# A change to a kernel

A Trainium2 kernel in Tile. Each change is traced through the code before it is run; then its result is given, and at the end why.

## The inputs

From the reference program:

~~~python
D_MODEL = 1024
BATCH = 1
SEQ = 256
DEPTH = 2
MIX_A = D_MODEL // 2
RET_HEADS = 4
RET_HEAD_DIM = (D_MODEL - MIX_A) // RET_HEADS
RET_WIDTH = RET_HEADS * RET_HEAD_DIM
IN_COLS = 2 * MIX_A + 4 * RET_WIDTH
CONV_WIDTH = 31
RET_CHUNK = 128
ROPE_BASE = 10000.0
S5_GROUP = 16
S5_GROUPS = D_MODEL // S5_GROUP
S5_STATE = 64
D_FF = 4 * D_MODEL
N_EVEN = (DEPTH + 1) // 2
N_ODD = DEPTH // 2
EPS = 1e-6
DEPTH_2 = 1
MEM_LEN = 256
GLA_HEADS = 4
GLA_DK = 64
GLA_DV = 128
GLA_RANK = 16
GLA_TAU = 16.0
GLA_CHUNK = 64
GLA_QK = GLA_HEADS * GLA_DK
GLA_V = GLA_HEADS * GLA_DV
FOX_HEADS = 4
FOX_HD = 128
FOX_W = FOX_HEADS * FOX_HD
FOX_BLOCK = 128
MEM_HEADS = 4
MEM_HD = 128
MEM_W = MEM_HEADS * MEM_HD
N_BRANCH = 3
BRANCH_W = 512
D_FF_2 = -(-8 * D_MODEL // (3 * 256)) * 256
IN_SIZES = (GLA_QK, GLA_QK, GLA_V, GLA_V, GLA_RANK,
            FOX_W, FOX_W, FOX_W, FOX_HEADS,
            MEM_W,
            N_BRANCH * D_MODEL)
IN_WIDTH = sum(IN_SIZES)
def setup_inputs(seed=0):
    out = dict(first_inputs(seed))
    for name, value in second_inputs(seed + 1).items():
        if name != "x":
            out[name + "_2"] = value
    return out
def setup_inputs(seed=0):
    import zlib
    import numpy as np
    out = dict(_drawn_inputs(seed))
    spreads = {}
    factors = {'conv_b': 8.0,
     'cln_g': 5.587,
     'cln_b': 8.0,
     's5_lam_re': 64.0,
     'g_mix_2': 3.464,
     'b_gla_a_2': 3.838,
     'g_gla_out_2': 8.0,
     'b_fox_f_2': 5.384,
     'g_fox_q_2': 8.0,
     'g_fox_k_2': 23.315,
     'g_mem_2': 8.0,
     'g_mem_q_2': 8.0,
     'g_mem_k_2': 8.0,
     'b_gate_2': 2.913,
     'g_ffn_2': 11.907}
    for name, (base, spread) in spreads.items():
        noise = np.random.default_rng([zlib.crc32(name.encode()), seed]).standard_normal(out[name].shape)
        drawn = base * np.exp(spread * noise) if base else spread * noise
        out[name] = jnp.asarray(drawn.astype(out[name].dtype))
    for name, factor in factors.items():
        out[name] = (out[name] * factor).astype(out[name].dtype)
    return out
~~~

## The kernel

This version passes the check below. Parts that the changes do not touch are left out, as marked.

~~~python
import math
from contextlib import ExitStack, contextmanager
import numpy as np
import concourse.bass as bass
from concourse import mybir
F32 = mybir.dt.float32
F32R = mybir.dt.float32r
U8 = mybir.dt.uint8
I32 = mybir.dt.int32
AF = mybir.ActivationFunctionType
ALU = mybir.AluOpType
MT = bass.MemoryType
T = 256
EPS = 1e-6
# ... lines 15 to 23 left out
def layout(v):
# ... lines 25 to 30 stand in the diff
    fox = np.zeros((128, 1), np.float32)
    fox[32:36, 0] = f(v["b_fox_f_2"])[0]
    vec = [cols(v["norm_g"]), cols(v["ada_b"]), cols(v["conv_b"]), cols(v["cln_g"]), cols(v["cln_b"]), cols(v["s5_d"]),
           cols(v["norm_f"]), cols(v["g_mix_2"]), cols(v["g_gla_out_2"]), cols(v["b_gla_a_2"]), cols(v["g_fox_q_2"]),
           cols(v["g_fox_k_2"]), cols(v["g_mem_2"]), cols(v["g_mem_q_2"]), cols(v["g_mem_k_2"]), cols(v["b_gate_2"]),
           cols(v["g_ffn_2"]), fox, cols(v["c"]),
# ... lines 37 to 44 stand in the diff
    d["w_out"] = dense(f(v["w_out"])[0], 512)
# ... lines 46 to 65 stand in the diff
    bc = []
    for r in ("re", "im"):
        b = f(v["s5_b_" + r])[0].reshape(2, 4, 16, 64, 16)
# ... lines 69 to 76 left out
    half = 64
# ... lines 78 to 86 left out
    ident = np.eye(128)
# ... lines 88 to 97 left out
class Fill:
    def __init__(self, *gens):
        self.gens = list(gens)
# ... lines 101 to 113 left out
    def drain(self, left=0):
        while len(self.gens) > left:
            for _ in self.gens.pop(0):
# ... lines 117 to 142 stand in the diff
        self.n = 0
# ... lines 144 to 150 left out
        self.tsteps, self.tj = (0, 1, 2, 2, 2), (2, 2, 2, 2)
        self.sq_tags = ("q2",) * 4
# ... lines 153 to 156 left out
        self.s4 = 4
        self.rates = (1.25, 0.375, (0, 0, 0), 0.25, (0, 0))
# ... lines 159 to 170 left out
        self.pc_tag = self.pb_tag = "at"
# ... lines 172 to 176 left out
    def each(fn, args):
        for a in args:
            fn(*a)
            yield
# ... lines 181 to 204 left out
    def held_at(self, ends):
        bb = self.nc.cur_bb.bb
        info = mybir.DependencyInfo(mybir.DependencyClass.NoSync, mybir.DependencyReason.DATA)
        m = len(bb.instructions)
        yield
        for i in list(bb.instructions)[m:]:
            if i.engine in ends:
                self.tc.add_manual_dep(i, ends[i.engine], info)
    def pinned(self, fill):
# ... lines 214 to 217 left out
        fill.drain()
# ... lines 219 to 221 left out
    def behind(self, fill, n=None):
        DVE = mybir.EngineType.DVE
        self.after(fill, self.rate if n is None else n, DVE, self.last(DVE))
    def q(self, what):
        return getattr(self.nc, self.queue.get(what, "sync"))
    def name(self, p):
        self.n += 1
        return f"{p}{self.n}"
    def sb(self, shape, dt=F32, tag=None):
        n = int(np.prod(shape[1:])) * (1 if dt == U8 else 4)
        tag = tag or ("s8" if n > 4096 else "s4" if n > 2048 else "s2" if n > 1024 else "s1" if n > 256 else "s0")
        return self.pools[tag].tile(shape, dt, name=self.name(tag), tag=tag)
    def ps(self, tag="at"):
        return self.psum[tag].tile([128, 512], F32, name=self.name(tag), tag=tag)
    def keep(self, shape, name, dt=F32):
        return self.cpool.tile(shape, dt, name=name)
    def load(self, src, kn, n):
        w = self.wr.tile([128, 2048], F32, name=self.name("w"), tag="w")[:, :kn * n].rearrange("p (k n) -> p k n", n=n)
        self.nc.sync.dma_start(w, src)
        return w
    def split(self, w, kn, n):
        hi = self.wh.tile([128, 2048], F32R, name=self.name("hi"), tag="hi")[:, :kn * n].rearrange("p (k n) -> p k n", n=n)
        lo = self.wh.tile([128, 2048], F32R, name=self.name("lo"), tag="lo")[:, :kn * n].rearrange("p (k n) -> p k n", n=n)
        m = kn // self.nsplit if kn % self.nsplit == 0 else kn
        for k in range(0, kn, m):
            self.hilo(hi[:, k:k + m], lo[:, k:k + m], w[:, k:k + m])
        return hi, lo
    def piece(self, name, j, k0=0, kn=8, n=256):
        src = self.I[name][j][:, k0:k0 + kn, :]
        return self.split(self.load(src, kn, n), kn, n)
    def hilo(self, hi, lo, h):
        self.nc.scalar.activation(hi, h, AF.Copy)
        self.nc.vector.tensor_tensor(lo, h, hi.bitcast(F32), op=ALU.subtract)
    def mm3(self, ps, sh, sl, mh, ml, start, stop):
        mm = self.nc.tensor.matmul
        mm(ps, sh, mh, start=start, stop=False, skip_group_check=True)
        mm(ps, sh, ml, start=False, stop=False, skip_group_check=True)
        mm(ps, sl, mh, start=False, stop=stop, skip_group_check=True)
    def lin(self, ps, W, act, ks, start=True, stop=True, cols=(0, 1)):
        for n, (k, ka) in enumerate(ks):
            for ci, c in enumerate(cols):
# ... lines 263 to 274 stand in the diff
        ve.tensor_scalar(g.bitcast(I32), v.bitcast(I32), -0.5, 1597463007.0, op0=ALU.mult, op1=ALU.add)
        for n in range(3):
            ve.scalar_tensor_tensor(t, v, -0.5, g, op0=ALU.mult, op1=ALU.mult)
            ve.tensor_tensor(t, t, g, op=ALU.mult)
            o = out if n == 2 and out is not None else g
            ve.scalar_tensor_tensor(o, t, 1.5, g, op0=ALU.add, op1=ALU.mult)
        return o
    def rsqrt_eps(self, ms, out=None):
# ... lines 283 to 324 stand in the diff
        nc.sync.dma_start(self.vec, self.I["vec"])
        self.ident = self.keep([128, 128], "ident")
# ... lines 327 to 333 stand in the diff
        c = self.col("c", 0, 8)
        t = self.sb([128, 8])
        nc.scalar.activation(t, c, AF.Tanh, scale=0.5)
# ... lines 337 to 343 left out
        ps = self.ps("fa")[:, 0:256]
# ... lines 345 to 376 left out
    def modv(self, l, which):
        return self.mod[l][:, 8 * which:8 * which + 8]
    def modg(self, l, which, norm):
        g = self.keep([128, 8], self.name("modg"))
# ... lines 381 to 390 stand in the diff
        with ExitStack() as es:
            for t, b in bufs.items():
                self.pools[t] = es.enter_context(self.tc.tile_pool(name=self.name("phase"), bufs=b, reuse_waits="tile"))
            yield
        self.pools = old
    def pair(self, tag="mm"):
        return self.ps(tag).rearrange("p (c t) -> p c t", c=2)
    def mixer0(self, x, h, fill, need, after_conv, each):
        nc = self.nc
        piece = self.piece
        def step_piece(*a):
            self.np = getattr(self, "np", 0) + 1
            if self.np > self.nofill:
                fill.step(self.rate)
            return piece(*a)
        K8 = [(k, k) for k in range(8)]
# ... lines 407 to 418 left out
        acc = self.sb([128, 4, T])
# ... lines 420 to 441 left out
        for s in range(2):
            dst = self.sb([128, 4, T])
            for j in range(2):
# ... lines 445 to 452 left out
                nc.vector.tensor_tensor(dst[:, 2 * j:2 * j + 2], t1, t2, op=ALU.add)
# ... lines 454 to 463 stand in the diff
            G = self.sb([128, 2, 2, T])
            nc.sync.dma_start(G, self.I["const"][:, C_G + 1024 * j:C_G + 1024 * j + 1024].rearrange("p (h m t) -> p h m t", h=2, m=2))
            po = self.pair("at")
# ... lines 467 to 475 left out
            sq, o = self.sb([128, 2, T], tag="q2"), self.sb([128, 2, T])
# ... lines 477 to 480 left out
        for j in range(2):
# ... lines 482 to 488 left out
            pb = self.spread(ms[j]).rearrange("p (a t) -> p a t", a=2)
# ... lines 490 to 502 stand in the diff
        for ch in range(4):
            nc.tensor.matmul(mu, self.inv512, acc[:, ch], start=ch == 0, stop=ch == 3)
        xc = acc
# ... lines 506 to 510 left out
                sq = self.sb([128, 2, T], tag="q2")
# ... lines 512 to 520 left out
        for ch in range(4):
# ... lines 522 to 526 left out
            self.hilo(ah[:, ch], al[:, ch], t)
        need()
# ... lines 529 to 542 stand in the diff
            hid[q] = hh, hl
            for j in range(2):
                ps = self.pair()
                self.lin(ps, self.piece(f"fc1_{l}", 2 * q + j), h, K8)
                r = self.sb([128, 2, T])
                nc.scalar.activation(r, ps, AF.Relu)
                if (2 * q + j) % 4 in self.sq_act[l]:
                    nc.scalar.activation(r, r, AF.Square)
                else:
                    nc.vector.tensor_tensor(r, r, r, op=ALU.mult)
                self.hilo(hh[:, 2 * j:2 * j + 2], hl[:, 2 * j:2 * j + 2], r)
                self.behind(fill)
                if l == 0:
                    self.paced(self.tsteps[3] if q else self.tsteps[4])
# ... lines 557 to 570 stand in the diff
        fc1(0)
        for q in range(8):
            if q < 7:
                fc1(q + 1)
            fc2(q)
    def tiny(self, shape=(128, 64), dt=F32):
        self.nt = getattr(self, "nt", 0) + 1
        return self.prep.tile(list(shape), dt, name=f"tiny{self.nt}")
# ... lines 579 to 584 left out
        tt = eng.tensor_tensor
        tt(t[0], a[0], b[0], op=ALU.mult)
        tt(t[1], a[1], b[1], op=ALU.mult)
        tt(o[0], t[0], t[1], op=ALU.subtract)
        tt(t[0], a[0], b[1], op=ALU.mult)
        tt(t[1], a[1], b[0], op=ALU.mult)
        tt(o[1], t[0], t[1], op=ALU.add)
# ... lines 592 to 617 left out
        nc, I, v = self.nc, self.I, self.nc.vector
# ... lines 619 to 642 left out
        c2 = float(np.float32(2 * math.pi - c1))
# ... lines 644 to 658 left out
        den, f, nr = self.early("ea"), [self.early(), self.early()], self.early("eb")
# ... lines 660 to 665 left out
        v.tensor_tensor(n, nr, lr, op=ALU.mult)
# ... lines 667 to 670 left out
        v.tensor_tensor(a, nr, li, op=ALU.mult)
# ... lines 672 to 709 left out
        bufs = {"V": 2, "bc": 3}.get(tag, 1)
# ... lines 711 to 763 left out
            pk = self.ps("fp")
# ... lines 765 to 786 left out
                pt = self.ps("fp")
# ... lines 788 to 797 left out
    def paced(self, n):
        ET = mybir.EngineType
        bb = self.nc.cur_bb.bb
        info = mybir.DependencyInfo(mybir.DependencyClass.NoSync, mybir.DependencyReason.DATA)
        ends = {e: self.last(e) for e in self.pins}
        if self.pin_sp:
            ends[ET.SP] = self.last(ET.SP)
        m = len(bb.instructions)
        self.tables.step(n)
        for i in list(bb.instructions)[m:]:
            if i.engine in ends:
                self.tc.add_manual_dep(i, ends[i.engine], info)
    def s5(self, x, u, fill, need, between, each, l=1):
        nc, v = self.nc, self.nc.vector
        H2 = self.sb([128, 16, 8, 16])
        for ih in range(2):
# ... lines 814 to 833 left out
        Y = self.sb([128, 8, 16, 16])
# ... lines 835 to 856 left out
        tt = v.tensor_tensor
        mt = []
# ... lines 859 to 877 left out
            pX = self.ps("mm").rearrange("p (i r d q) -> p i r d q", i=2, r=2, d=2)
# ... lines 879 to 895 left out
            t = [self.sb([128, 2, 8, 32], tag="q2") for _ in range(2)]
# ... lines 897 to 922 left out
        def finish(ih):
# ... lines 924 to 926 left out
            for t2 in range(2):
                po = self.ps("mm").rearrange("p (t e j) -> p t e j", t=4, e=4)
                for t in range(4):
                    src = Y[:, 4 * t2 + t, 8 * ih:8 * ih + 8].rearrange("p i c -> p (i c)")
                    nc.tensor.transpose(po[:, t].rearrange("p e j -> p (e j)"), src, self.ident)
                for e in range(4):
                    ut = u[:, ih, 4 * t2:4 * t2 + 4, e]
# ... lines 934 to 940 stand in the diff
# ... lines 941 to 959 left out
        between()
# ... lines 961 to 998 stand in the diff
            ps = self.pair()
            self.lin(ps, self.piece(name, j), h, [(k, k) for k in range(8)])
            d = dst[:, 2 * n:2 * n + 2]
            sq = self.sb([128, 2, T], tag="q2")
# ... lines 1003 to 1016 left out
        ms = self.ps(self.pc_tag)[:, 0:4]
# ... lines 1018 to 1024 left out
        sq = self.sb([128, 2, T], tag="q2")
# ... lines 1026 to 1031 left out
        nc.scalar.activation(t, t, AF.Tanh, scale=0.5)
        nc.scalar.activation(t, t, AF.Ln, scale=0.5, bias=self.half[0:z.shape[0], 0:1])
        nc.vector.scalar_tensor_tensor(out, z, 0.0, t, op0=ALU.min, op1=ALU.add)
    def memory(self):
        nc = self.nc
# ... lines 1037 to 1044 stand in the diff
            nc.scalar.activation(hh[:, c], m[:, c], AF.Copy, scale=g[:, c:c + 1])
            nc.vector.scalar_tensor_tensor(hl[:, c], m[:, c], g[:, c:c + 1], hh[:, c].bitcast(F32), op0=ALU.mult, op1=ALU.subtract)
        yield
# ... lines 1048 to 1078 stand in the diff
        tt = v.tensor_tensor
        K8 = [(k, k) for k in range(8)]
        rb2 = rb[:, None, :].to_broadcast([128, 2, T])
# ... lines 1082 to 1109 left out
        fill = Fill(self.each(gate, [(i, j) for i in range(3) for j in range(4)]))
        ps = self.ps()[:, :T]
        W = self.piece("w_small", 0, n=128)
# ... lines 1113 to 1119 left out
        pa = self.pair("at")
# ... lines 1121 to 1131 left out
        nc.scalar.activation(en, cm, AF.Exp, scale=-1.0)
# ... lines 1133 to 1136 left out
        tt(er, ep, rb2, op=ALU.mult)
        tt(en, en, rb2, op=ALU.mult)
        tt(eo, eo, rb2, op=ALU.mult)
# ... lines 1140 to 1144 left out
        nc.scalar.copy(cq, pc[:, 0:8].rearrange("p (b h) -> p b h", b=2))
        ncum = self.sb([4, T])
# ... lines 1147 to 1153 stand in the diff
            self.lin(pg, self.piece("w_in2", 4 + c), h, K8)
# ... lines 1155 to 1159 left out
        ps = self.pair()
        self.lin(ps, self.piece("w_in2", 0), h, K8)
        v.scalar_tensor_tensor(qi, ps, 0.125, er, op0=ALU.mult, op1=ALU.mult)
        ps = self.pair()
        self.lin(ps, self.piece("w_in2", 1), h, K8)
        tt(ki, ps, en, op=ALU.mult)
        tt(ko, ps, eo, op=ALU.mult)
# ... lines 1167 to 1218 left out
        fq, fk, fv = self.sb([128, 4, T]), self.sb([128, 4, T]), self.sb([128, 2, 512])
        rq = self.keep([128, 8, 2], "rq")
        A = self.sb([128, 4, 384])
        for g in range(2):
# ... lines 1223 to 1225 left out
            for a in range(2):
                hd = 2 * g + a
                for b, (o, nk) in enumerate(((0, 128), (128, 256))):
# ... lines 1229 to 1235 stand in the diff
            L = self.sb([128, 2, T])[:, :].rearrange("p a t -> p (a t)")
            for b, (o, nk) in enumerate(((0, 128), (128, 256))):
# ... lines 1238 to 1260 left out
        mk, mv = self.mk, self.mv
# ... lines 1262 to 1291 left out
        fill.drain()
        self.mark("b2.branch")
        mh, ml = self.sb([128, 8, T], F32R, "h"), self.sb([128, 8, T], F32R, "h")
        for n, i in enumerate((0, 1, 2)):
            for j in range(2):
                W = self.piece("w_br", i * 2 + j, kn=4, n=512)
                for c2 in range(2):
# ... lines 1299 to 1302 left out
                    if n:
# ... lines 1304 to 1325 stand in the diff
            hid[q] = hh, hl
            for j in range(nj):
# ... lines 1328 to 1334 left out
                tt(t, t, pu, op=ALU.mult)
# ... lines 1336 to 1349 stand in the diff
                up(q + 1)
            down(q)
    def build(self, stop=None):
        nc = self.nc
        with ExitStack() as es:
# ... lines 1355 to 1357 left out
            self.psum = {t: pool("ps" + t, b, space=MT.PSUM) for t, b in (("mm", 2), ("at", 4), ("fa", 1), ("fp", 1))}
            self.pools = {t: pool(t, b) for t, b in (("h", 2), ("s2", self.n2), ("q2", self.nq), ("s1", self.n1), ("s0", 12))}
# ... lines 1360 to 1366 stand in the diff
            if self.lam_first:
# ... lines 1368 to 1385 left out
            Fill(self.ada(0, 1), self.ada(0, 0)).drain()
            order = [(0, k) for k in (2, 3, 4, 5)] + [(1, k) for k in range(6)]
            ada = Fill(*((self.ada_v if (l, k) in self.onv else self.ada)(l, k) for l, k in order))
            need = lambda l, k: ada.drain(len(order) - 1 - order.index((l, k)))
            self.rate = self.rates[0]
            with self.phase(s4=self.m4, ap=1, cv=self.ncv):
                self.mark("norm0")
# ... lines 1393 to 1402 stand in the diff
            self.tables.gens.append(self.s5_turns())
            with self.phase(s4=4):
                self.mark("norm0f")
# ... lines 1406 to 1416 stand in the diff
            self.rate = self.rates[2]
            with self.phase(s8=4):
# ... lines 1419 to 1421 left out
                def between():
# ... lines 1423 to 1426 left out
                    ACT = mybir.EngineType.Activation
# ... lines 1428 to 1442 stand in the diff
                    self.after(mem, self.memat[1], mybir.EngineType.PE, glu_end)
                h = self.normed(x, r, self.modg(1, 4, 1), self.modv(1, 3))
                if not self.mempace:
                    self.after(mem, self.memat[1], mybir.EngineType.PE, glu_end)
# ... lines 1447 to 1485 stand in the diff
    from concourse.bass_utils import run_bass_kernel_spmd
# ... lines 1487 to 1495 stand in the diff
~~~

## The check

Each version is built for the chip and then run in the instruction-level simulator with its race detector on. The run must end, and the outputs must be finite and agree with the reference within bounds. A version can fail by a data race, a semaphore race, a deadlock, NaN or inf, wrong values, a read of memory that it has not written, or a refusal by the build. The simulator fills memory that was never written with NaN and refuses most reads of bytes that still belong to an earlier tile. Tile gives a tile its slot at its first write; tiles of one tag take their slots in the order in which the code first writes them, while other ready work may be reordered; a deadlock over slots is found when the kernel is built.

## Change 1, to the kernel above

~~~diff
--- before.py
+++ after.py
@@ -25,6 +25,7 @@
     f = lambda a: np.asarray(a)
     con = np.ascontiguousarray
     cols = lambda a: f(a).reshape(-1, 128).T
+    tokens = lambda a: con(a.reshape(2, 128, 1024).transpose(1, 0, 2))
     def dense(w, nc=256):
         K, N = w.shape
         return con(w.reshape(K // 128, 128, N // nc, nc).transpose(2, 1, 0, 3))
@@ -37,8 +38,10 @@
            f(v["conv_w"])[0].reshape(31, 4, 128).transpose(2, 1, 0).reshape(128, 124)]
     d = {"vec": con(np.concatenate(vec, 1))}
     assert d["vec"].shape[1] == NVEC
-    d["x"] = con(f(v["x"])[0].T.reshape(8, 128, T).transpose(1, 0, 2))
+    d["x"] = tokens(f(v["x"])[0])
     d["mem"] = con(f(v["mem_2"])[0].T.reshape(8, 128, T).transpose(1, 0, 2))
+    d["mem_t"] = tokens(f(v["mem_2"])[0])
+    d["norm_f"] = f(v["norm_f"]).reshape(1, 1024)
     d["ada"] = con(f(v["ada_w"]).reshape(2, 4, 2, 128, 6, 8, 4, 32).transpose(0, 4, 1, 3, 2, 6, 5, 7).reshape(2, 6, 4, 128, 2048))
     d["ada_t"] = con(f(v["ada_w"]).reshape(2, 1024, 6, 4, 2, 128).transpose(0, 2, 3, 5, 4, 1).reshape(2, 6, 4, 128, 2048))
     d["w_in"] = dense(f(v["w_in"])[0])
@@ -46,20 +49,22 @@
     for l in range(2):
         d[f"fc1_{l}"] = dense(f(v["w_fc1"])[l])
         d[f"fc2_{l}"] = dense(f(v["w_fc2"])[l], 512)
-    d["glu_a"] = dense(f(v["w_glu_a"])[0])
-    d["glu_b"] = dense(f(v["w_glu_b"])[0])
+    d["glu_a"] = dense(f(v["w_glu_a"])[0], 512)
+    d["glu_b"] = dense(f(v["w_glu_b"])[0], 512)
     w2 = f(v["w_in_2"])[0]
-    d["w_in2"] = dense(np.concatenate([w2[:, :1536], w2[:, 1552:3088], w2[:, 3092:]], 1))
+    w2m = np.concatenate([w2[:, :1536], w2[:, 1552:3088], w2[:, 3092:]], 1)
+    d["w_in2"] = dense(w2m)
+    d["w_v"] = con(np.stack([dense(a, 512)[0] for a in (f(v["w_in"])[0][:, 2048:2560], w2m[:, 512:1024], w2m[:, 2560:3072], f(v["w_mem_kv_2"])[0][:, 512:])]))
     small = np.zeros((1024, 128), np.float32)
     small[:, 0:16], small[:, 32:36] = w2[:, 1536:1552], w2[:, 3088:3092]
     d["w_small"] = dense(small, 128)
     d["w_a2"] = con(f(v["w_gla_a2_2"])[0])
-    d["w_mkv"] = dense(f(v["w_mem_kv_2"])[0])
+    d["w_mkv"] = dense(f(v["w_mem_kv_2"])[0][:, :512])
     d["w_br"] = con(np.concatenate([dense(f(v["w_branch_2"])[0, i], 512) for i in range(3)]))
-    d["w_out2"] = dense(f(v["w_out_2"])[0])
+    d["w_out2"] = dense(f(v["w_out_2"])[0], 512)
     d["w_gate"] = dense(f(v["w_ffn_gate_2"])[0])
     d["w_up"] = dense(f(v["w_ffn_up_2"])[0])
-    d["w_down"] = dense(f(v["w_ffn_down_2"])[0])
+    d["w_down"] = dense(f(v["w_ffn_down_2"])[0], 512)
     gp = lambda a: f(a)[0].reshape(2, 4, 16, 64).transpose(0, 3, 2, 1).reshape(128, 64)
     d["lam_re"], d["lam_im"] = con(gp(v["s5_lam_re"])), con(gp(v["s5_lam_im"]))
     d["lstep"] = con(f(v["s5_log_step"])[0].reshape(2, 4, 16).transpose(0, 2, 1).reshape(2, 64))
@@ -117,26 +122,22 @@
                 pass
         self.credit = 0.0
 class Sums:
-    def __init__(self, k, w=None, m=1):
-        self.k, self.w, self.m, self.n, self.ps = k, w or (lambda c: k.inv1024[:, 0:1]), m, 0, None
-    def add(self, x):
-        k, i = self.k, self.n
-        sq = k.sb([128, 2, T], tag=k.sq_tags[i])
-        k.nc.scalar.activation(sq, x[:, 2 * i:2 * i + 2], AF.Square)
-        self.total()
-        self.sq, self.n = sq, i + 1
-    def total(self):
-        k, m, n0 = self.k, self.m, 2 * self.n - 2
-        if n0 < 0:
-            return
-        self.ps = k.ps(k.pc_tag) if self.ps is None else self.ps
-        for n in (n0, n0 + 1):
-            for b in range(2):
-                k.nc.tensor.matmul(self.ps[:, m * b:m * b + m], self.sq[:, n - n0, 128 * b:128 * b + 128], self.w(n), start=n == 0 and b == 0,
-                                   stop=n == 7 and b == 1, skip_group_check=True)
-    def get(self):
-        self.total()
-        return self.ps[:, 0:2 * self.m].rearrange("p (b m) -> p b m", m=self.m)
+    def __init__(self, k):
+        self.k, self.ss, self.done = k, k.keep([128, 2, 2], k.name("ss")), set()
+    def add(self, x, b, m):
+        k = self.k
+        k.nc.scalar.activation(k.sb([128, 512], tag="q2"), x[:, b, 512 * m:512 * m + 512], AF.Square, scale=1 / 32, accum_out=self.ss[:, b, m:m + 1])
+        self.done.add((b, m))
+    def fill(self, x):
+        for b in range(2):
+            for m in range(2):
+                if (b, m) not in self.done:
+                    self.add(x, b, m)
+    def rsqrt(self, out, b):
+        k = self.k
+        t = k.sb([128, 1])
+        k.nc.vector.scalar_tensor_tensor(t, self.ss[:, b, 0:1], EPS, self.ss[:, b, 1:2], op0=ALU.add, op1=ALU.add)
+        k.rsqrt(t, out)
 class K:
     def __init__(self, tc, I, out, dbg):
         self.tc, self.nc, self.I, self.out, self.dbg = tc, tc.nc, I, out, dbg or {}
@@ -263,12 +264,16 @@
                 s = slice(c * 128, c * 128 + 128)
                 self.mm3(ps[:, ci], W[0][:, k, s], W[1][:, k, s], act[0][:, ka], act[1][:, ka],
                          start and n == 0 and ci == 0, stop and n == len(ks) - 1 and ci == len(cols) - 1)
-    def lin_tok(self, ps, W, act):
-        for k in range(8):
-            for c in range(2):
-                s = slice(c * 128, c * 128 + 128)
-                self.mm3(ps[:, c], act[0][:, k, s], act[1][:, k, s], W[0][:, k], W[1][:, k],
-                         k == 0 and c == 0, k == 7 and c == 1)
+    def tok_mm(self, ps, W, act, ks, start=True, stop=True):
+        mm = self.nc.tensor.matmul
+        halves, steps = (0, 1), list(enumerate(ks))
+        order = [(b, n) for b in halves for n in steps] if stop else [(b, n) for n in steps for b in halves]
+        for b, (n, (k, ka)) in order:
+            s = slice(128 * b, 128 * b + 128)
+            first, last = start and n == 0, stop and n == len(ks) - 1
+            mm(ps[b], act[0][:, ka, s], W[0][:, k], start=first, stop=False, skip_group_check=True)
+            mm(ps[b], act[1][:, ka, s], W[0][:, k], start=False, stop=False, skip_group_check=True)
+            mm(ps[b], act[0][:, ka, s], W[1][:, k], start=False, stop=last, skip_group_check=True)
     def rsqrt(self, v, out=None):
         ve = self.nc.vector
         g, t = self.sb(list(v.shape)), self.sb(list(v.shape))
@@ -283,42 +288,61 @@
         v = self.sb(list(ms.shape))
         self.nc.vector.tensor_scalar_add(v, ms, EPS)
         return self.rsqrt(v, out)
-    def sumsq(self, x, st=None):
-        st = st or Sums(self)
-        while st.n < 4:
-            st.add(x)
-        return st.get()
     def spread(self, cols, tag=None):
         n = cols.shape[1]
         pb = self.ps(tag or self.pb_tag)[:, :128 * n]
         for b in range(n):
             self.nc.tensor.matmul(pb[:, 128 * b:128 * b + 128], cols[:, b:b + 1].to_broadcast([128, 128]), self.ident, start=True, stop=True)
         return pb
+    def flipped(self, x, r=None):
+        nc = self.nc
+        for b in range(2):
+            for m in range(2):
+                yield b, m, self.flip(x, b, m, r)
+    def flip(self, x, b, m, r=None):
+        nc = self.nc
+        xs = x[:, b, 512 * m:512 * m + 512]
+        if r is not None:
+            t = self.sb([128, 512])
+            nc.vector.tensor_scalar_mul(t, xs, r[:, b:b + 1])
+            xs = t
+        ps = self.ps("mm").rearrange("p (c t) -> p c t", c=4)
+        for c in range(4):
+            nc.tensor.transpose(ps[:, c], xs[:, 128 * c:128 * c + 128], self.ident)
+        return ps
     def rms(self, x, st=None):
-        ms = self.sumsq(x, st)
-        return self.spread(self.rsqrt_eps(ms[:, :, 0]))
+        st = st or Sums(self)
+        st.fill(x)
+        r = self.keep([128, 2], self.name("rms"))
+        for b in range(2):
+            st.rsqrt(r[:, b:b + 1], b)
+        return r
     def gained(self, x, g):
         hh, hl = self.sb([128, 8, T], F32R, "h"), self.sb([128, 8, T], F32R, "h")
-        def make(j):
-            for c in (2 * j, 2 * j + 1):
-                self.nc.scalar.activation(hh[:, c], x[:, c], AF.Copy, scale=g[:, c:c + 1])
-                self.nc.vector.scalar_tensor_tensor(hl[:, c], x[:, c], g[:, c:c + 1], hh[:, c].bitcast(F32), op0=ALU.mult, op1=ALU.subtract)
+        def make(b, m):
+            ps = self.flip(x, b, m)
+            for c in range(4):
+                n, s = 4 * m + c, slice(128 * b, 128 * b + 128)
+                self.nc.scalar.activation(hh[:, n, s], ps[:, c], AF.Copy, scale=g[:, n:n + 1])
+                self.nc.vector.scalar_tensor_tensor(hl[:, n, s], ps[:, c], g[:, n:n + 1], hh[:, n, s].bitcast(F32), op0=ALU.mult, op1=ALU.subtract)
         return (hh, hl), make
+    def rowed(self, cols, out):
+        for b in range(2):
+            self.nc.scalar.copy(out[:, 512 * b:512 * b + 512], self.spread(cols[:, 4 * b:4 * b + 4]))
     def col(self, name, i=0, n=1):
         a = VEC[name][0] + i
         return self.vec[:, a:a + n]
     def normed(self, x, r, g, shift):
         nc = self.nc
         hh, hl = self.sb([128, 8, T], F32R, "h"), self.sb([128, 8, T], F32R, "h")
-        for c in range(8):
-            h = self.sb([128, T])
-            nc.vector.scalar_tensor_tensor(h, x[:, c], g[:, c:c + 1], r, op0=ALU.mult, op1=ALU.mult)
-            nc.scalar.activation(hh[:, c], h, AF.Identity, bias=shift[:, c:c + 1])
-            nc.vector.scalar_tensor_tensor(hl[:, c], h, shift[:, c:c + 1], hh[:, c].bitcast(F32), op0=ALU.add, op1=ALU.subtract)
+        for b, m, ps in self.flipped(x, r):
+            h = self.sb([128, 4, 128])
+            for c in range(4):
+                n = 4 * m + c
+                nc.vector.tensor_scalar(h[:, c], ps[:, c], g[:, n:n + 1], shift[:, n:n + 1], op0=ALU.mult, op1=ALU.add)
+            o = slice(4 * m, 4 * m + 4), slice(128 * b, 128 * b + 128)
+            self.hilo(hh[:, o[0], o[1]], hl[:, o[0], o[1]], h)
         return hh, hl
-    def dump(self, name, ap):
-        if name in self.dbg:
-            self.nc.sync.dma_start(self.dbg[name], ap)
     def setup(self):
         nc = self.nc
         self.vec = self.keep([128, NVEC], "vec")
@@ -327,7 +351,7 @@
         nc.sync.dma_start(self.ident, self.I["const"][:, C_ID:C_ID + 128])
         self.half = self.keep([128, 1], "half")
         nc.vector.memset(self.half, 0.5)
-        for d in (1024, 512, 128):
+        for d in (512, 128):
             t = self.keep([128, 128], f"inv{d}")
             nc.gpsimd.memset(t, 1.0 / d)
             setattr(self, f"inv{d}", t)
@@ -381,10 +405,11 @@
         self.nc.vector.scalar_tensor_tensor(g, self.modv(l, which), 1.0, self.col("norm_g", 16 * l + 8 * norm, 8),
                                             op0=ALU.add, op1=ALU.mult)
         return g
-    def residual(self, x, j, ps, gate):
-        for c in range(2):
-            n = 2 * j + c
-            self.nc.vector.scalar_tensor_tensor(x[:, n], ps[:, c], gate[:, n:n + 1], x[:, n], op0=ALU.mult, op1=ALU.add)
+    def residual(self, x, b, m, ps, gate):
+        xs = x[:, b, 512 * m:512 * m + 512]
+        t = self.sb([128, 512])
+        self.nc.vector.tensor_tensor(t, ps, gate[:, 512 * m:512 * m + 512], op=ALU.mult)
+        self.nc.vector.tensor_tensor(xs, xs, t, op=ALU.add)
     @contextmanager
     def phase(self, **bufs):
         old = dict(self.pools)
@@ -454,10 +479,11 @@
             qk.append(dst)
         q, k = qk
         v = self.sb([128, 2, 512])
+        ps = [self.ps("mm") for _ in range(2)]
         for j in range(2):
-            ps = self.pair()
-            self.lin_tok(ps, step_piece("w_in", 8 + j), h)
-            nc.scalar.copy(v[:, :, 256 * j:256 * j + 256], ps)
+            self.tok_mm(ps, step_piece("w_v", 0, 4 * j, 4, 512), h, [(k, 4 * j + k) for k in range(4)], start=j == 0, stop=j == 1)
+        for b in range(2):
+            nc.scalar.copy(v[:, b], ps[b])
         rh, rl, ah, al = (self.sb([128, 4, T], F32R) for _ in range(4))
         os, ms = [], []
         for j in range(2):
@@ -490,13 +516,12 @@
             nc.vector.tensor_tensor(gs, gs, pb, op=ALU.mult)
             self.hilo(rh[:, 2 * j:2 * j + 2], rl[:, 2 * j:2 * j + 2], gs)
         self.mark("m0.ln")
-        po = [self.pair() for _ in range(2)] + [self.pair("at") for _ in range(2)]
+        po = [[self.ps("mm") for _ in range(2)], [self.ps("at") for _ in range(2)]]
         def out(k0, act, **kw):
             for m in range(2):
-                W = step_piece("w_out", m, k0, 4, 512)
-                for j in range(2):
-                    self.lin(po[2 * m + j], W, act, [(k, k) for k in range(4)], cols=(2 * j, 2 * j + 1), **kw)
-                    yield 2 * m + j
+                self.tok_mm(po[m], step_piece("w_out", m, k0, 4, 512), act, [(k, k) for k in range(4)], **kw)
+                for b in range(2):
+                    yield b, m
         fill.step(self.fills[0])
         self.paced(self.tsteps[0])
         mu = self.ps()[:, :T]
@@ -529,14 +554,15 @@
         self.paced(self.tsteps[1])
         for j in out(4, (rh, rl), stop=False):
             pass
-        for j in out(0, (ah, al), start=False):
-            self.residual(x, j, po[j], self.modv(0, 2))
-            each(j)
-            self.paced(self.tj[j])
+        self.rowed(self.modv(0, 2), self.grow)
+        for n, (b, m) in enumerate(out(0, (ah, al), start=False)):
+            self.residual(x, b, m, po[m][b], self.grow)
+            each(b, m)
+            self.paced(self.tj[n])
     def ffn(self, x, h, l, fill, need, each):
         nc = self.nc
         K8 = [(k, k) for k in range(8)]
-        acc = [self.pair("at") for _ in range(4)]
+        acc = [[self.ps("at") for _ in range(2)] for _ in range(2)]
         hid = {}
         def fc1(q):
             hh, hl = self.sb([128, 4, T], F32R), self.sb([128, 4, T], F32R)
@@ -557,14 +583,14 @@
         def fc2(q):
             if q == 7:
                 need()
-            for j in range(2):
-                W = self.piece(f"fc2_{l}", j, 4 * q, 4, 512)
-                for c2 in range(2):
-                    n = 2 * j + c2
-                    self.lin(acc[n], W, hid[q], K8[:4], start=q == 0, stop=q == 7, cols=(2 * c2, 2 * c2 + 1))
-                    if q == 7:
-                        self.residual(x, n, acc[n], self.modv(l, 5))
-                        each(n)
+                self.rowed(self.modv(l, 5), self.grow)
+            for m in range(2):
+                W = self.piece(f"fc2_{l}", m, 4 * q, 4, 512)
+                self.tok_mm(acc[m], W, hid[q], K8[:4], start=q == 0, stop=q == 7)
+                if q == 7:
+                    for b in range(2):
+                        self.residual(x, b, m, acc[m][b], self.grow)
+                        each(b, m)
                 self.behind(fill)
                 if l == 0:
                     self.paced(self.tsteps[3] if q else self.tsteps[4])
@@ -934,7 +960,7 @@
                     v.scalar_tensor_tensor(ut, ut, self.col("s5_d", 2 * e + ih), po[:, :, e], op0=ALU.mult, op1=ALU.add)
             nc.scalar.activation(u[:, ih], u[:, ih], AF.Gelu_apprx_tanh)
             for e in range(4):
-                self.hilo(zh[:, 2 * e + ih].rearrange("p (t j) -> p t j", t=8), zl[:, 2 * e + ih].rearrange("p (t j) -> p t j", t=8), u[:, ih, :, e])
+                self.hilo(zh[:, 2 * e + ih].rearrange("p (j t) -> p t j", t=8), zl[:, 2 * e + ih].rearrange("p (j t) -> p t j", t=8), u[:, ih, :, e])
         if self.warm:
             nc.scalar.activation(self.sb([128, 1]), self.half, AF.Gelu_apprx_tanh)
         tabs = {ip: load(ip) for ip in range(self.ahead)}
@@ -961,38 +987,43 @@
         need()
         hg = self.keep([128, 8], "hgate")
         v.tensor_scalar_mul(hg, self.modv(l, 2), 0.5)
-        ks = [(k, k) for k in (0, 2, 4, 6, 1, 3, 5, 7)]
-        for j in range(4):
-            pa, pb = self.pair(), self.pair("fp")
-            if j == 0:
-                with self.held_at(scanned):
-                    Wa, Wb = self.piece("glu_a", j), self.piece("glu_b", j)
-            else:
-                Wa, Wb = self.piece("glu_a", j), self.piece("glu_b", j)
-            self.lin(pa, Wa, z, ks)
-            self.lin(pb, Wb, z, ks)
-            t = self.sb([128, 2, T])
-            nc.scalar.activation(t, pb, AF.Tanh, scale=0.5)
-            v.scalar_tensor_tensor(t, t, 1.0, pa, op0=ALU.add, op1=ALU.mult)
-            for c in range(2):
-                n = 2 * j + c
-                xv = x[:, n].rearrange("p (j t) -> p t j", t=8)
-                v.scalar_tensor_tensor(xv, t[:, c].rearrange("p (t j) -> p t j", t=8), hg[:, n:n + 1], xv, op0=ALU.mult, op1=ALU.add)
-            each(j)
-            self.behind(fill, self.rates[2][2])
+        self.rowed(hg, self.grow)
+        ks = [[(n, 2 * n + ih) for n in range(4)] for ih in range(2)]
+        half = lambda name, m, ih: self.split(self.load(self.I[name][m][:, ih::2], 4, 512), 4, 512)
+        for m in range(2):
+            pa, pb = [self.ps("mm") for _ in range(2)], [self.ps() for _ in range(2)]
+            for ih in range(2):
+                if m == 0 and ih == 0:
+                    with self.held_at(scanned):
+                        Wb, Wa = half("glu_b", m, ih), half("glu_a", m, ih)
+                    self.tok_mm(pb, Wb, z, ks[ih], start=True, stop=False)
+                    self.tok_mm(pa, Wa, z, ks[ih], start=True, stop=False)
+                else:
+                    self.tok_mm(pb, half("glu_b", m, ih), z, ks[ih], start=ih == 0, stop=ih == 1)
+                    self.tok_mm(pa, half("glu_a", m, ih), z, ks[ih], start=ih == 0, stop=ih == 1)
+            for b in range(2):
+                t = self.sb([128, 512])
+                nc.scalar.activation(t, pb[b], AF.Tanh, scale=0.5)
+                v.scalar_tensor_tensor(t, t, 1.0, pa[b], op0=ALU.add, op1=ALU.mult)
+                s = slice(512 * m, 512 * m + 512)
+                v.tensor_tensor(t, t, self.grow[:, s], op=ALU.mult)
+                v.tensor_tensor(x[:, b, s], x[:, b, s], t, op=ALU.add)
+                each(b, m)
+            self.behind(fill, 2 * self.rates[2][2])
     def modulated(self, x, r, g, shift):
         u = self.sb([128, 2, 8, 4, 32])
-        for c in (0, 2, 4, 6, 1, 3, 5, 7):
-            h = self.sb([128, T])
-            self.nc.vector.scalar_tensor_tensor(h, x[:, c], g[:, c:c + 1], r, op0=ALU.mult, op1=ALU.mult)
-            self.nc.scalar.activation(u[:, c % 2, :, c // 2], h.rearrange("p (j s) -> p s j", s=8), AF.Identity, bias=shift[:, c:c + 1])
+        for b, m, ps in self.flipped(x, r):
+            for c in range(4):
+                n = 4 * m + c
+                o = u[:, n % 2, :, n // 2, 16 * b:16 * b + 16]
+                self.nc.scalar.activation(o, ps[:, c].rearrange("p (j s) -> p s j", s=8), AF.Identity, scale=g[:, n:n + 1], bias=shift[:, n:n + 1])
         return u
-    def tok(self, dst, name, js, h, rc):
-        for n, j in enumerate(js):
-            ps = self.pair()
-            self.lin_tok(ps, self.piece(name, j), h)
-            for b in range(2):
-                self.nc.scalar.activation(dst[:, b, 256 * n:256 * n + 256], ps[:, b], AF.Copy, scale=rc[:, b:b + 1])
+    def tok(self, dst, i, h, rc):
+        ps = [self.ps("mm") for _ in range(2)]
+        for j in range(2):
+            self.tok_mm(ps, self.piece("w_v", i, 4 * j, 4, 512), h, [(k, 4 * j + k) for k in range(4)], start=j == 0, stop=j == 1)
+        for b in range(2):
+            self.nc.scalar.activation(dst[:, b], ps[b], AF.Copy, scale=rc[:, b:b + 1])
     def heads(self, dst, name, js, h, g, rc, out=None):
         nc, v = self.nc, self.nc.vector
         for n, j in enumerate(js):
@@ -1037,8 +1068,9 @@
         self.mk, self.mv = self.mkv.tile([128, 4, T], F32, name="mk"), self.mkv.tile([128, 2, 512], F32, name="mv")
         m = self.wr.tile([128, 2048], F32, name="m", tag="w").rearrange("p (c t) -> p c t", c=8)
         nc.sync.dma_start(m, self.I["mem"])
-        rc = self.keep([128, 2], "rcm")
-        self.rsqrt_eps(self.sumsq(m)[:, :, 0], rc)
+        mt = self.wr.tile([128, 2048], F32, name="mt", tag="w").rearrange("p (b n) -> p b n", b=2)
+        nc.sync.dma_start(mt, self.I["mem_t"])
+        rc = self.rms(mt)
         g = self.col("g_mem", 0, 8)
         hh, hl = (self.memh.tile([128, 8, T], F32R, name=n) for n in ("mhh", "mhl"))
         for c in range(8):
@@ -1048,31 +1080,27 @@
         for n in range(2):
             self.heads(self.mk[:, 2 * n:2 * n + 2], "w_mkv", (n,), (hh, hl), self.col("g_mem_k"), rc)
             yield
-        for n in range(2):
-            self.tok(self.mv[:, :, 256 * n:256 * n + 256], "w_mkv", (2 + n,), (hh, hl), rc)
-            yield
+        self.tok(self.mv, 3, (hh, hl), rc)
+        yield
     def norm2_begin(self, x):
         v, nf = self.nc.vector, self.col("norm_f", 0, 8)
-        w = self.keep([128, 8, 2], "nw")
         self.gg = self.keep([128, 8], "gg")
         v.tensor_tensor(self.gg, nf, self.col("g_mix", 0, 8), op=ALU.mult)
-        v.memset(w[:, :, 0], 1.0 / 1024)
-        v.scalar_tensor_tensor(w[:, :, 1], nf, 1.0 / 1024, nf, op0=ALU.mult, op1=ALU.mult)
-        return Sums(self, lambda c: w[:, c], 2)
-    def norm2(self, x, st):
+        src = self.I["norm_f"]
+        self.nc.sync.dma_start(self.nrow, bass.AP(tensor=src.tensor, offset=src.offset, ap=[[0, 128], [1, 1024]]))
+        return Sums(self), Sums(self)
+    def norm2(self, x, sx, sy):
         nc, v = self.nc, self.nc.vector
-        nf = self.col("norm_f", 0, 8)
-        ms = self.sumsq(x, st)
-        rc, r1, t = self.keep([128, 2], "rc"), self.sb([128, 2]), self.sb([128, 2])
-        self.rsqrt_eps(ms[:, :, 0], r1)
-        v.tensor_tensor(t, r1, r1, op=ALU.mult)
-        v.tensor_tensor(t, t, ms[:, :, 1], op=ALU.mult)
+        rc, r1, t = self.keep([128, 2], "rc"), self.rms(x, sx), self.sb([128, 2])
+        sy.fill(x)
+        v.tensor_tensor(t, sy.ss[:, :, 0], sy.ss[:, :, 1], op=ALU.add)
+        v.tensor_tensor(t, t, r1, op=ALU.mult)
+        v.tensor_tensor(t, t, r1, op=ALU.mult)
         v.tensor_tensor(rc, r1, self.rsqrt_eps(t), op=ALU.mult)
         rb = self.keep([128, T], "rb")
         nc.scalar.copy(rb, self.spread(rc))
-        r = self.spread(r1)
-        for c in range(8):
-            v.scalar_tensor_tensor(x[:, c], x[:, c], nf[:, c:c + 1], r, op0=ALU.mult, op1=ALU.mult)
+        for b in range(2):
+            v.tensor_scalar_mul(x[:, b], x[:, b], r1[:, b:b + 1])
         return rc, rb
     def block2(self, x, h, rc, rb, each):
         nc, v = self.nc, self.nc.vector
@@ -1147,7 +1175,7 @@
         v.tensor_scalar_mul(ncum, cum, -1.0)
         self.mark("b2.gla")
         gv = self.sb([128, 2, 512])
-        self.tok(gv, "w_in2", (2, 3), h, rc)
+        self.tok(gv, 1, h, rc)
         gs = self.sb([128, 4, T])
         for c in range(2):
             pg = self.pair()
@@ -1229,7 +1257,7 @@
                     v.scalar_tensor_tensor(A[:, hd, o:o + nk], pn[:, 256 * a:256 * a + nk], cq[:, b, hd:hd + 1], causal[:, T - nk:], op0=ALU.add, op1=ALU.add)
         self.heads(fq, "w_in2", (6, 7), h, gq[:, 0:1], rc, rq[:, 0:4])
         self.heads(fk, "w_in2", (8, 9), h, self.col("g_fox_k"), rc)
-        self.tok(fv, "w_in2", (10, 11), h, rc)
+        self.tok(fv, 2, h, rc)
         def fox(hd, po):
             pl = self.ps()
             m, d = self.sb([128, 2]), self.sb([128, 2])
@@ -1304,22 +1332,24 @@
                         tt(gates[i][:, s], gates[i][:, s], gates[(0, 1, 2)[n - 1]][:, s], op=ALU.add)
                     if n == 2:
                         self.hilo(mh[:, s], ml[:, s], gates[i][:, s])
-        for j in range(4):
-            ps = self.pair()
-            self.lin(ps, self.piece("w_out2", j), (mh, ml), K8)
-            v.scalar_tensor_tensor(x[:, 2 * j:2 * j + 2], ps, 0.5, x[:, 2 * j:2 * j + 2], op0=ALU.mult, op1=ALU.add)
-            each(j)
-    def swiglu(self, x, h, rb):
+        for m in range(2):
+            ps = [self.ps() for _ in range(2)]
+            for j in range(2):
+                self.tok_mm(ps, self.piece("w_out2", m, 4 * j, 4, 512), (mh, ml), [(k, 4 * j + k) for k in range(4)], start=j == 0, stop=j == 1)
+            for b in range(2):
+                xs = x[:, b, 512 * m:512 * m + 512]
+                v.scalar_tensor_tensor(xs, ps[b], 0.5, xs, op0=ALU.mult, op1=ALU.add)
+                each(b, m)
+    def swiglu(self, x, h, r, rb):
         nc, v = self.nc, self.nc.vector
         tt = v.tensor_tensor
         K8 = [(k, k) for k in range(8)]
-        acc = [self.pair("at") for _ in range(4)]
+        acc = [[self.ps("at") for _ in range(2)] for _ in range(2)]
         hid = {}
         parts = ((0, 4), (4, 4), (8, 3))
         bc = rb[:, None, :].to_broadcast([128, 2, T])
-        rh = self.keep([128, T], "rh")
-        v.tensor_scalar_mul(rh, rb, 0.5)
-        bch = rh[:, None, :].to_broadcast([128, 2, T])
+        rh = self.keep([128, 2], "rh")
+        v.tensor_scalar_mul(rh, r, 0.5)
         def up(q):
             j0, nj = parts[q]
             hh, hl = self.sb([128, 8, T], F32R), self.sb([128, 8, T], F32R)
@@ -1336,14 +1366,16 @@
                 self.hilo(hh[:, 2 * j:2 * j + 2], hl[:, 2 * j:2 * j + 2], t)
         def down(q):
             j0, nj = parts[q]
-            for j in range(4):
-                self.lin(acc[j], self.piece("w_down", j, 2 * j0, 2 * nj), hid[q], [(k, k) for k in range(2 * nj)], start=q == 0, stop=q == 2)
+            for m in range(2):
+                for k0 in range(0, 2 * nj, 4):
+                    kn = min(4, 2 * nj - k0)
+                    W = self.piece("w_down", m, 2 * j0 + k0, kn, 512)
+                    self.tok_mm(acc[m], W, hid[q], [(k, k0 + k) for k in range(kn)], start=q == 0 and k0 == 0, stop=q == 2 and k0 + kn == 2 * nj)
                 if q == 2:
-                    s = slice(2 * j, 2 * j + 2)
-                    t = self.sb([128, 2, T])
-                    tt(t, acc[j], bch, op=ALU.mult)
-                    tt(x[:, s], t, x[:, s], op=ALU.add)
-                    nc.sync.dma_start(self.out[:, s], x[:, s])
+                    for b in range(2):
+                        xs = x[:, b, 512 * m:512 * m + 512]
+                        v.scalar_tensor_tensor(xs, acc[m][b], rh[:, b:b + 1], xs, op0=ALU.mult, op1=ALU.add)
+                        nc.sync.dma_start(self.out[:, b, 512 * m:512 * m + 512], xs)
         up(0)
         for q in range(3):
             if q < 2:
@@ -1360,7 +1392,8 @@
             self.dram = pool("dram", 1, space=MT.DRAM)
             rpool = lambda n, b: self.tc.tile_pool(name=n, bufs=b, side="right", reuse_waits="tile")
             self.setup()
-            x = self.keep([128, 8, T], "x")
+            x = self.keep([128, 2, 1024], "x")
+            self.grow = self.keep([128, 1024], "grow")
             prep_pool, prep_a = rpool("prep", 1), rpool("prepa", 1)
             self.prep, self.prep_a = prep_pool.__enter__(), prep_a.__enter__()
             prep = Fill(self.s5_prep())
@@ -1393,10 +1426,9 @@
                 h = self.normed(x, self.rms(x), self.modg(0, 1, 0), self.modv(0, 0))
                 self.mark("mixer0")
                 st = Sums(self)
-                self.mixer0(x, h, ada, lambda: need(0, 2), begin, lambda j: st.add(x))
+                self.mixer0(x, h, ada, lambda: need(0, 2), begin, lambda b, m: st.add(x, b, m))
                 need(0, 4)
                 self.after(ada, self.rates[4][1], mybir.EngineType.PE, self.last(mybir.EngineType.PE))
-                self.dump("x1", x)
             self.rate = self.rates[1]
             e_pool = self.tc.tile_pool(name="E", bufs=1, reuse_waits="tile")
             self.E = e_pool.__enter__().tile([128, 2, 64, 32], F32, name="E")
@@ -1406,11 +1438,10 @@
                 h = self.normed(x, self.rms(x, st), self.modg(0, 4, 1), self.modv(0, 3))
                 self.mark("ffn0")
                 st = Sums(self)
-                self.ffn(x, h, 0, ada, lambda: need(0, 5), lambda j: st.add(x))
+                self.ffn(x, h, 0, ada, lambda: need(0, 5), lambda b, m: st.add(x, b, m))
                 need(1, 1)
                 ada.settle()
                 self.tables.drain()
-                self.dump("x2", x)
             prep_pool.__exit__(None, None, None)
             tab_pools = ExitStack()
             self.tabs = {t: tab_pools.enter_context(rpool("tab" + t, b)) for t, b in self.ntab.items()}
@@ -1428,15 +1459,15 @@
                     self.after(mem, self.memat[0], ACT, self.last(ACT))
                 mem, mem_pools, memh_pool = None, ExitStack(), rpool("memh", 1)
                 st = Sums(self)
-                self.s5(x, u, ada, lambda: need(1, 2), between, lambda j: st.add(x))
+                self.s5(x, u, ada, lambda: need(1, 2), between, lambda b, m: st.add(x, b, m))
                 need(1, 4)
                 glu_end = self.last(mybir.EngineType.PE)
-                self.dump("x3", x)
             e_pool.__exit__(None, None, None)
             c_pool = self.tc.tile_pool(name="c2", bufs=1, reuse_waits="tile")
             self.c2 = c_pool.__enter__().tile([128, 1024], F32, name="c2")
             self.rate = self.rates[3]
-            with self.phase(s4=4):
+            with self.phase(s4=4, nr=1):
+                self.nrow = self.sb([128, 1024], tag="nr")
                 self.mark("norm1f")
                 r = self.rms(x, st)
                 if self.mempace:
@@ -1447,39 +1478,40 @@
                 self.crow()
                 self.mark("ffn1")
                 self.pc_tag, self.pb_tag = "fa", "fp"
-                st = self.norm2_begin(x)
+                sx, sy = self.norm2_begin(x)
                 made = []
-                def each(j):
-                    if j == 0:
+                def each(b, m):
+                    if not made:
                         made.append(self.gained(x, self.gg))
-                    made[0][1](j)
-                    st.add(x)
+                    made[0][1](b, m)
+                    sx.add(x, b, m)
+                    xs, ms = x[:, b, 512 * m:512 * m + 512], self.nrow[:, 512 * m:512 * m + 512]
+                    nc.vector.tensor_tensor(xs, xs, ms, op=ALU.mult)
+                    sy.add(x, b, m)
                 self.ffn(x, h, 1, ada, lambda: need(1, 5), each)
-                self.dump("x4", x)
             c_pool.__exit__(None, None, None)
             mem.step(self.memat[2])
             mem.drain()
             memh_pool.__exit__(None, None, None)
             with self.phase(s8=3, s4=self.s4, l2=6, ys=6):
                 self.mark("norm2")
-                rc, rb = self.norm2(x, st)
-                self.dump("x5", x)
+                rc, rb = self.norm2(x, sx, sy)
                 self.mark("block2")
                 st = Sums(self)
                 out = []
-                def each(j):
-                    if j == 0:
+                def each(b, m):
+                    if not out:
                         out.append(self.gained(x, self.col("g_ffn", 0, 8)))
-                    out[0][1](j)
-                    st.add(x)
+                    out[0][1](b, m)
+                    st.add(x, b, m)
                 self.block2(x, made[0][0], rc, rb, each)
             mem_pools.close()
             with self.phase(s8=4):
                 self.mark("norm2f")
-                rb = self.keep([128, T], "rb2")
-                nc.scalar.copy(rb, self.rms(x, st))
+                r, rb = self.rms(x, st), self.keep([128, T], "rb2")
+                nc.scalar.copy(rb, self.spread(r))
                 self.mark("swiglu")
-                self.swiglu(x, out[0][0], rb)
+                self.swiglu(x, out[0][0], r, rb)
 def kernel(**inputs):
     import concourse.bacc as bacc
     import concourse.tile as tile
@@ -1487,9 +1519,9 @@
     nc = bacc.Bacc("TRN2", target_bir_lowering=False, num_devices=1)
     arrays = {f"in_{n}_dram": a for n, a in layout(inputs).items()}
     I = {n[3:-5]: nc.dram_tensor(n, a.shape, mybir.dt.from_np(a.dtype), kind="ExternalInput").ap() for n, a in arrays.items()}
-    out = nc.dram_tensor("out_0_dram", (128, 8, T), F32, kind="ExternalOutput").ap()
+    out = nc.dram_tensor("out_0_dram", (128, 2, 1024), F32, kind="ExternalOutput").ap()
     with tile.TileContext(nc, schedule_with_timeline_sim=True) as tc:
         K(tc, I, out, None).build()
     r = run_bass_kernel_spmd(nc, [arrays], core_ids=[0])
     got = r.results[0]["out_0_dram"]
-    return np.ascontiguousarray(got.transpose(2, 1, 0).reshape(1, T, 1024))
+    return np.ascontiguousarray(got.transpose(1, 0, 2).reshape(1, T, 1024))
~~~

### Trace

1. Hunks in order.
- `layout`: `x`, `mem_t` become token-major `[128, 2, 1024]`; `norm_f` row added; `glu_a`, `glu_b`, `w_out2`, `w_down` get 512-wide blocks; `w_v` added; `w_mkv` loses its second half.
- `Sums`: PSUM sums become Square with `accum_out` into a kept `ss`; scratch tag `q2`.
- `lin_tok` becomes `tok_mm`: token-major products into two PSUM tiles.
- `sumsq` goes; `flip`, `flipped`, `rowed` are added (`mm` tiles; `spread` tiles of `pb_tag`); `gained`, `normed` transpose first.
- `inv1024` goes. `residual` reads a gate row, `self.grow`.
- `mixer0`, `ffn`: accumulators become pairs of `[128, 512]` tiles; `rowed` fills `grow`.
- `s5`, `modulated`, `tok`: token-major output, permuted `zh`/`zl`.
- `memory`, `norm2_begin`, `norm2`: second copy `mt`, row `nrow`, two `Sums`.
- `block2`, `swiglu`, `build`, `kernel`: the same layout; phase tag `nr`; output `[128, 2, 1024]`.

2. Layout. Do the new weight slices name the old columns? The old mixer used `w_in` blocks 8 and 9, columns 2048:2560; the first `w_v` entry is `[:, 2048:2560]`. Old `w_in2` blocks 2, 3 are 512:1024 and 10, 11 are 2560:3072; both match. Memory's blocks 2, 3 are 512: onward. `tokens` puts token 128b+p at `[p, b]`, and the final transpose(1, 0, 2) reverses it. Closed.

3. `Sums`. `scale=1 / 32` inside Square gives x²/1024, so the two `accum_out` columns add to the mean square. All four are written by `add` or `fill` before `rsqrt` reads them: (0,0), (0,1), (1,0), (1,1). The scratch is 512 floats, as the old `[128, 2, T]` was. Closed.

4. `tok_mm`. Each `ps[b]` is its own 512-float bank. With k=0 and `start=True`, the first of three matmuls clears that bank's bits; the others add. In `mixer0` the second call has `start=False`, so it accumulates. The Trainium skill's PSUM page says `first_mm` clears the whole 2 KiB bank, and no second group shares the bank. Closed.

5. `flip`, `normed`, `gained`. Four 128-column fp32 transposes fill one bank and nothing accumulates. `normed` multiplies by r per token, then uses two fp32 pointer scalars. `gained` reads one PSUM tensor and one SBUF tensor on the Vector engine, which is within the one-PSUM-input limit. Closed.

6. `rowed`. It calls `self.spread(cols[:, 4 * b:4 * b + 4])` twice. `spread` takes `self.ps(tag or self.pb_tag)[:, :128 * n]`; with n=4 that is 512 floats, one bank. The printed setting is `self.pc_tag = self.pb_tag = "at"`, and the next printed change is `self.pc_tag, self.pb_tag = "fa", "fp"` under `self.mark("ffn1")`. The PSUM pools are `("mm", 2), ("at", 4), ("fa", 1), ("fp", 1)`: eight banks, four of them `at`. Each caller that runs while `pb_tag` is "at" must therefore leave an `at` slot free.

7. `mixer0` as caller. `po` holds two `mm` and two `at` tiles from `out(4, ...)` until the residuals. `mu` and the other statistics temporaries are used before this point. Does `rowed` find a slot? The two `po[1]` tiles leave two slots; the two spread tiles can take these once the statistics have been read, and nothing printed makes those reads depend on `grow`. The suspicion does not hold here.

8. `ffn(..., 0, ...)` as caller. `acc = [[self.ps("at") for _ in range(2)] for _ in range(2)]` makes four `at` tiles.
- Trip q=0: `tok_mm(acc[0], ...)` and `tok_mm(acc[1], ...)`, `start=True`, give all four their slots. `at` is now full: 4 of 4.
- Trip q=3: the same tiles accumulate; no slot returns.
- Trip q=7: `need()` runs, then `self.rowed(self.modv(l, 5), self.grow)` comes before the loop over m. Its first `spread` wants a fifth `at` tile.
When is a slot returned? An `acc` tile is released after its last accessor, the `residual` in the q=7 trip, line `tensor_tensor(t, ps, gate[...])`. That line reads `gate`, which is `self.grow`.

9. Is the circle complete? The residual of `acc[0][0]` waits for `grow`. `grow` is written by `nc.scalar.copy(out[...], self.spread(...))`, which waits for the spread matmuls. Those need an `at` slot, hence the release of one of the four `acc` tiles. Every such release waits for a residual, and all four residuals read `grow`. Reordering cannot help, because each edge is data or slot, not queue order.

10. Could an older value of `grow` satisfy the residual? It was written in `mixer0`, but the new copies stand before the residuals in program order and overwrite the same bytes, so the residuals depend on the new copies. The edge stands.

11. Could `pb_tag` differ in ffn0? From `Fill(self.ada(0, 1), ...)` through `self.ffn(x, h, 0, ...)` every line of `build` is printed, and none sets it. Some lines of `build` before that and parts of `mixer0` are left out; nothing printed in them moves the tag, and the later assignment to "fp" is the only change shown. The old ffn0 also used `at` for its sums, but `Sums.total` first asked for a tile on the second `add`, after `acc[0]` had its residual, so a slot was free. Its gate came from `self.modv(0, 5)` directly, with no PSUM tile.

12. Remaining callers. In ffn1, `pb_tag` is "fp", a separate bank, so `rowed` gets a slot outside `acc`. In `s5`, `rowed(hg, ...)` precedes the `pb` tiles, and `at` there holds no open accumulator in the printed lines. `block2` uses two `at` tiles per m, each released by its residual, which needs no row.

13. `s5` order. The new "p (j t)" view puts token 8j+t at its natural place, and `modulated` writes j range 16b to 16b+15 for half b: 16·8 = 128 tokens. `ks` pairs weight k=n of `ih::2` with activation 2n+ih, the same channel. Closed.

14. `norm2`. `sy.ss` holds the mean square of x·nf; times r1 twice, it is the mean square of the normed x. `nrow` is loaded in `norm2_begin` before `each` reads it. `mt` and `m` take two `w` tiles; the count of `wr` is in a left-out line. Space growth is `grow` at 4 KiB and `nrow` at 4 KiB in one phase; the total cannot be formed. Other uses of `inv1024` would stand in left-out lines.

15. Weighing. The slot circle in ffn0's `fc2(7)` is certain on every schedule given the printed `pb_tag`, and the build finds it before any value is computed. The space total is only a possibility. The forecast is a deadlock over the `at` slots.

Verdict before the run: it deadlocks (chance of passing: 5 in 100).

### Result

The version deadlocked.

~~~text
DeadlockException: Deadlock detected!
Tile at679_4896 (needed by I-4897, InstMatmult from kernel.py::295) is waiting for a slot of tag 'at' of pool 'psat' (bufs=4); all of that tag's slots are held by at385_2436, at386_2437, at387_2438, at388_2439.
Tile h778_5452 (needed by I-5453, InstDMACopy from kernel.py::879) is waiting for a slot of tag 'h' of pool 'h' (bufs=2); all of that tag's slots are held by h729_5155, h732_5170.
Tile dm740_5209 (needed by I-5219, InstMemset from kernel.py::897) is waiting for a slot of tag 'dm' of pool 'tabdm' (bufs=2); all of that tag's slots are held by dm730_5158, dm734_5176.
Tile Wt787_5520 (needed by I-5521, InstDMACopy from kernel.py::879) is waiting for a slot of tag 'w' of pool 'wr' (bufs=4); all of that tag's slots are held by Vt735_5179, Wt733_5173, Wt739_5206, Wt752_5289.
Tile Mt789_5524 (needed by I-5525, InstDMACopy from kernel.py::893) is waiting for a slot of tag 'Mt' of pool 'tabMt' (bufs=2); all of that tag's slots are held by Mt731_5159, Mt741_5210.
Tile Vt790_5535 (needed by I-5536, InstDMACopy from kernel.py::879) is waiting for a slot of tag 'lo' of pool 'wh' (bufs=2); all of that tag's slots are held by Vt766_5378, Wt763_5363.
If the tiles on a line above must be live at the same time, raise bufs= for their tag or give some of them another tag.
  line 1523, in kernel: with tile.TileContext(nc, schedule_with_timeline_sim=True) as tc:
~~~

## Trying a fix

Steps 8 and 9 found it: `at679_4896`, requested at line 295 in `spread`, waits for `at385_2436` to `at388_2439`, the four `acc` tiles. The repair tried here gives `ffn`'s row another bank; `mm` holds no open accumulator there, whereas `mixer0` holds both `mm` slots and keeps the default.

~~~diff
--- before.py
+++ after.py
@@ -327,7 +327,7 @@
                 self.nc.vector.scalar_tensor_tensor(hl[:, n, s], ps[:, c], g[:, n:n + 1], hh[:, n, s].bitcast(F32), op0=ALU.mult, op1=ALU.subtract)
         return (hh, hl), make
-    def rowed(self, cols, out):
+    def rowed(self, cols, out, tag=None):
         for b in range(2):
-            self.nc.scalar.copy(out[:, 512 * b:512 * b + 512], self.spread(cols[:, 4 * b:4 * b + 4]))
+            self.nc.scalar.copy(out[:, 512 * b:512 * b + 512], self.spread(cols[:, 4 * b:4 * b + 4], tag))
     def col(self, name, i=0, n=1):
         a = VEC[name][0] + i
@@ -584,5 +584,5 @@
             if q == 7:
                 need()
-                self.rowed(self.modv(l, 5), self.grow)
+                self.rowed(self.modv(l, 5), self.grow, "mm")
             for m in range(2):
                 W = self.piece(f"fc2_{l}", m, 4 * q, 4, 512)
~~~

Before `fc2(7)` the last `fc1` has been written, and its `mm` pairs are read by `Relu` without `grow`. Both spread tiles therefore get slots, the copies fill `grow`, and the residuals release `acc`. No tile size changes. What remains are faults that the deadlock hid: `m` and `mt` in the four `w` slots that tables also use, and a race or wrong value in later phases. The slot cure itself is firm. Chance of passing: 77 in 100.

The patched version passed the check.

The run confirms that the deadlock is gone and that the faults named as possibly hidden do not show in the check; the patched version was not run on a chip. The patch cures the fault and keeps all of the change. The row now shares the two `mm` slots with the `fc1` pairs. This holds in the second `ffn` too, where the default tag is "fp", so that call gives up a separate bank. No run tested either call alone.

## Why change 1 failed

The deciding rule is the message's own: a tile waits while all slots of its tag are held. If every release of those slots needs the waiting tile's result, no order of the instructions can free one.

Before the change, the residual in `fc2` read `self.modv(l, 5)` directly, so evacuating an accumulator needed no further PSUM tile. The old `Sums` asked for its `at` tile only after a residual had been placed.

On a chip. The build stops while the instructions are being ordered, so no program exists and nothing reaches a chip.

The trace in hindsight. The forecast was right. Steps 8, 9 and 10 decided it: a full tag, a fifth tile wanted, and releases that depend on the new row. Step 11 rightly kept `pb_tag` at "at" although some lines are left out; the message's tag confirms it.

One entry is false: step 1 lists `modulated` under "token-major output". Its `u` stays `[128, 2, 8, 4, 32]`, with channels on partitions; only its input is token-major.

Step 7 rested partly on left-out lines. The patched version still calls `rowed` there with the default tag and passes, which settles that doubt. Step 14's unknown count of `wr` is 4 in the message, and its doubts about space and `inv1024` are closed by the patched version's pass.

To carry over. When a change places a helper that takes a PSUM tile between an accumulation and its evacuation, resolve the helper's default tag and count that tag's slots held by the accumulators. If the accumulators hold all of those slots and every evacuation needs the helper's result, no slot can return first.
